# A change to a kernel

A Trainium2 kernel in Tile for eight cores. Each change is traced through the code before it is run; then its result is given, and at the end why.

## The inputs

From the reference program:

~~~python
D_MODEL = 1024
BATCH = 1
SEQ = 1024
DEPTH = 1
D_MIX = D_MODEL
GDN_HEADS = 4
GDN_HEAD_DIM = 128
GDN_WIDTH = GDN_HEADS * GDN_HEAD_DIM
POOL_WINDOWS = (2, 4, 8, 16)
POOL_GROUPS = len(POOL_WINDOWS)
POOL_WIDTH = D_MIX - GDN_WIDTH
POOL_GROUP_DIM = POOL_WIDTH // POOL_GROUPS
CONV_K = 4
CHUNK = 64
D_FF = ((8 * D_MODEL // 3 + 255) // 256) * 256
D_IN = 4 * GDN_WIDTH + 2 * GDN_HEADS + POOL_WIDTH
N_MOD = 9
EPS = 1e-6
kernel_name = "hybrid_gdn_pool_macaron_adaln"
_drawn_inputs = setup_float32
def setup_float32(seed: int = 0) -> dict:
    key = jax.random.key(0)
    ks = jax.random.split(key, 24)
    f32 = jnp.float32
    L, D = DEPTH, D_MODEL
    def nrm(k, shape, scale):
        return jax.random.normal(k, shape, f32) * scale
    def gain(k, shape):
        return 1.0 + 0.02 * jax.random.normal(k, shape, f32)
    dt = jnp.exp(jax.random.uniform(ks[11], (L, GDN_HEADS), f32, np.log(1e-3), np.log(1e-1)))
    return {
        "x": nrm(ks[0], (BATCH, SEQ, D), 1.0),
        "c": nrm(ks[1], (BATCH, D), 1.0),
        "w_ada": nrm(ks[2], (L, D, N_MOD * D), 0.5 * D ** -0.5),
        "b_ada": nrm(ks[3], (L, N_MOD * D), 0.01),
        "norm_ffn1": gain(ks[4], (L, D)),
        "ffn1_gate": nrm(ks[5], (L, D, D_FF), D ** -0.5),
        "ffn1_up": nrm(ks[6], (L, D, D_FF), D ** -0.5),
        "ffn1_down": nrm(ks[7], (L, D_FF, D), D_FF ** -0.5),
        "norm_mix": gain(ks[8], (L, D)),
        "w_in": nrm(ks[9], (L, D, D_IN), D ** -0.5),
        "conv_w": nrm(ks[10], (L, CONV_K, 3 * GDN_WIDTH), CONV_K ** -0.5),
        "a_log": jnp.log(jax.random.uniform(ks[12], (L, GDN_HEADS), f32, 1.0, 16.0)),
        "dt_bias": dt + jnp.log(-jnp.expm1(-dt)),
        "gdn_norm": gain(ks[13], (L, GDN_HEAD_DIM)),
        "pool_w": nrm(ks[14], (L, POOL_GROUPS, POOL_GROUP_DIM, POOL_GROUP_DIM), POOL_GROUP_DIM ** -0.5),
        "pool_scale": gain(ks[15], (L, POOL_WIDTH)),
        "w_out": nrm(ks[16], (L, D_MIX, D), D_MIX ** -0.5),
        "norm_ffn2": gain(ks[17], (L, D)),
        "ffn2_gate": nrm(ks[18], (L, D, D_FF), D ** -0.5),
        "ffn2_up": nrm(ks[19], (L, D, D_FF), D ** -0.5),
        "ffn2_down": nrm(ks[20], (L, D_FF, D), D_FF ** -0.5),
        "final_norm": gain(ks[21], (D,)),
    }
def setup_float32(seed=0):
    import zlib
    import numpy as np
    out = dict(_drawn_inputs(seed))
    spreads = {}
    factors = {'b_ada': 5.518,
     'norm_ffn1': 8.0,
     'norm_mix': 8.0,
     'a_log': 2.745,
     'gdn_norm': 38.744,
     'pool_scale': 28.714,
     'norm_ffn2': 40.699,
     'final_norm': 7.84}
    for name, (base, spread) in spreads.items():
        noise = np.random.default_rng([zlib.crc32(name.encode()), seed]).standard_normal(out[name].shape)
        drawn = base * np.exp(spread * noise) if base else spread * noise
        out[name] = __import__('jax').numpy.asarray(drawn.astype(out[name].dtype))
    for name, factor in factors.items():
        out[name] = (out[name] * factor).astype(out[name].dtype)
    return out
def setup_inputs():
    return {k: jnp.asarray(v).astype(jnp.bfloat16) for k, v in setup_float32(0).items()}
~~~

## The kernel

This version passes the check below. Parts that the changes do not touch are left out, as marked.

~~~python
import math
import concourse.bass as bass
from concourse import mybir
from concourse.libnrt import PhysicalAddress, get_dma_mask_from_physical, logical_to_physical_core_id
BF = mybir.dt.bfloat16
F32 = mybir.dt.float32
I32 = mybir.dt.int32
AF = mybir.ActivationFunctionType
ALU = mybir.AluOpType
AX = mybir.AxisListType
GROUPS = [list(range(8))]
ALL = ("core_a", "core_b", "hbm")
EPS = 1e-6
HL = 16
TE = 128 + HL
OW = 1026
# ... lines 17 to 19 left out
PRE = 132
# ... lines 21 to 37 left out
def _body(tc, nc, pid, ins, outs, cp, bp, aw, ap, wp, op, pp, pq):
    def bank(name, dtype=F32):
        return pp.tile([128, 512 if dtype == F32 else 1024], dtype, tag="bank", name=name)
    def bank2(name, dtype=F32):
        return pq.tile([128, 512 if dtype == F32 else 1024], dtype, tag="bank2", name=name)
    def H(t, h):
        return t[:, h * 128:(h + 1) * 128]
    def pv(t, n):
        return t.rearrange("p (h t) -> p h t", h=n)
    def W(name, shape, dtype, offset):
        return aw.tile(shape, dtype, name=name, offset=offset)
    def P(name, shape, dtype, offset):
        return ap.tile(shape, dtype, name=name, offset=offset)
    def exchange(out, in_, **kw):
        with tc.collective(replica_groups=GROUPS, shared_outs=[out], sems=1) as cc:
            (recv,) = cc.sems
            inc = cc.remote_dma_broadcast_einops(out, in_, remote_sem=recv, **kw)
            cc.wait_inc(recv, inc, acquire=[out])
    def dep(later, earlier, sync=True):
        tc.add_manual_dep(later.ins, earlier.ins.name, mybir.DependencyInfo(
            mybir.DependencyClass.Sync if sync else mybir.DependencyClass.NoSync, mybir.DependencyReason.DATA), reason="order")
# ... lines 59 to 64 left out
    def act_t(*a, **kw):
        ins_ = nc.scalar.activation(*a, **kw)
        dep(ins_, tab["load"], False)
        tab["users"].append(ins_)
        return ins_
# ... lines 70 to 132 left out
    ident = cp.tile([128, 128], BF, name="ident")
# ... lines 134 to 149 left out
    cs = cp.tile([128, 1], BF, name="cs")
# ... lines 151 to 155 left out
        ps = bank("ps_mod" + nm)
# ... lines 157 to 164 left out
    def modsum(lo, hi, every):
        i1 = nc.vector.tensor_reduce(modc[:, lo:hi], every[:].rearrange("p r f -> p f r"), axis=AX.X, op=ALU.add)
        nc.vector.tensor_tensor(modc[:, lo:hi], modc[:, lo:hi], vec[:, lo:hi], op=ALU.add)
        return i1
    sc = cp.tile([128, 3, 8], F32, name="sc")
    def scales(i, m, v):
        nc.vector.tensor_scalar(sc[:, i], modc[:, m * 8:m * 8 + 8], 1.0, None, op0=ALU.add)
        return nc.vector.tensor_tensor(sc[:, i], sc[:, i], vec[:, v:v + 8], op=ALU.mult)
    def warm(n, after=None, bk=None):
        ps = (bk or bank)("warm")
        mm = after
        for _ in range(n):
            m1 = nc.tensor.matmul(ps[:, 0:256], lhsT=ones[:], rhs=wsrc[:], start=True, stop=True)
            if mm is not None:
                dep(m1, mm, False)
            mm = m1
        return mm
# ... lines 182 to 193 left out
    def norm_half(hf):
        for i in range(hf * 4, hf * 4 + 4):
# ... lines 196 to 201 left out
            elif i % 2 == 0:
                i1 = nc.scalar.activation(junk[:], xt[:, i], AF.Square, accum_out=ss[:, i:i + 1])
                if hf == 1:
                    dep(i1, last["a"], False)
            else:
                i1 = nc.vector.scalar_tensor_tensor(junk[:], xt[:, i], 1.0, xt[:, i], op0=ALU.mult, op1=ALU.mult,
# ... lines 208 to 233 left out
    for _ in norm_half(0):
        pass
    lastv = last["v"]
    def gate_up(gt, ut, rhs, width, nm, place, recvs):
# ... lines 238 to 269 left out
        with tc.collective(replica_groups=GROUPS, shared_outs=[r_[:] for r_ in recvs], sems=3) as cc:
            sems = cc.sems
            incs = []
            for c in range(3):
                gate(c, 1)
                up(c, 1)
                incs.append(cc.remote_dma_broadcast_einops(recvs[c][:], acts[c][:], remote_sem=sems[c],
# ... lines 277 to 290 left out
    for _ in range(2):
# ... lines 292 to 306 left out
    tri = cp.tile([128, 128], BF, name="tri")
# ... lines 308 to 314 left out
    maskt = cp.tile([128, 128], F32, name="maskt")
# ... lines 316 to 327 left out
    lmask = cp.tile([128, 7, 128], BF, name="lmask")
# ... lines 329 to 334 left out
    flag = cp.tile([128, 1], F32, name="flag")
# ... lines 336 to 338 left out
    invc = cp.tile([128, 4, 128], F32, name="invc")
# ... lines 340 to 356 left out
    xoT = op.tile([128, 8, TE], BF, name="xoT")
    hm = cp.tile([128, 2, 8], F32, name="hm")
    everyb, _ = modpart(16, 40, "b", wadaA, 0)
# ... lines 360 to 362 left out
    dw = bp.tile([128, 8 * OW], BF, name="dw", tag="xt")
# ... lines 364 to 367 left out
        ps = bank2("ps_xo", BF)
# ... lines 369 to 371 left out
    ps = bank2("ps_xh", BF)
# ... lines 373 to 379 left out
    for c in range(2):
        for n, (g, r) in enumerate(KSTEPS[c]):
            for b, (j0, j1) in enumerate(JB):
                for j in range(j0, j1):
                    nc.tensor.matmul(dps[b][:, (j - j0) * TE:(j - j0 + 1) * TE],
                                     lhsT=wd1[:, g, j * 128:(j + 1) * 128], rhs=rc1[c][:, r, :],
                                     start=(c == 0 and n == 0 and j == j0), stop=False)
    x1T = op.tile([128, 8, TE], F32, name="x1T")
    for b, (j0, j1) in enumerate(JB):
        for j in range(j0, j1):
            for n, (g, r) in enumerate(KSTEPS[2]):
                nc.tensor.matmul(dps[b][:, (j - j0) * TE:(j - j0 + 1) * TE],
                                 lhsT=wd1[:, g, j * 128:(j + 1) * 128], rhs=rc1[2][:, r, :],
                                 start=False, stop=(j == j1 - 1 and n == 7))
        for j in range(j0, j1):
            nc.vector.scalar_tensor_tensor(x1T[:, j], dps[b][:, (j - j0) * TE:(j - j0 + 1) * TE], hm[:, 0, j:j + 1],
                                           xoT[:, j], op0=ALU.mult, op1=ALU.add)
    def norm_T(xT, w, si, shift, out, nm):
        ps = bank("ps_n" + nm)
        for j0, j1 in (JB if nm == "2" else [(0, 4), (4, 6), (6, 8)]):
            sq = wp.tile([128, 512], BF, name="sqn")
            nc.scalar.activation(sq[:, 0:(j1 - j0) * w], xT[:, j0:j1].rearrange("p j t -> p (j t)"), AF.Square)
            for j in range(j0, j1):
                mm = nc.tensor.matmul(ps[:, 0:w], lhsT=ones[:], rhs=sq[:, (j - j0) * w:(j - j0 + 1) * w], start=j == 0, stop=j == 7)
        last["nm"] = mm
        warm(12 if nm == "2" else 8, mm)
        rstd = op.tile([128, TE], F32, name="rstd")
        act_t(rstd[:, 0:w], ps[:, 0:w], AF.Ln, scale=1.0 / 1024, bias=epst[:])
        act_t(rstd[:, 0:w], rstd[:, 0:w], AF.Exp, scale=-0.5)
        for q in range(4):
            tmp = P("tmpn%d" % q, [128, 2, TE], F32, (20576 if nm == "2" else 32768) + 1152 * q)
            nc.vector.tensor_tensor(tmp[:, :, 0:w], xT[:, 2 * q:2 * q + 2], rstd[:, 0:w].unsqueeze(1).to_broadcast([128, 2, w]),
                                    op=ALU.mult)
            for j in range(2 * q, 2 * q + 2):
# ... lines 414 to 416 left out
                if j % 2 == 0:
                    last["na"] = nc.scalar.activation(out[:, j], t_, AF.Identity, bias=b_, scale=a_)
                    tab["users"].append(last["na"])
                elif j == 7:
                    last["nv"] = nc.vector.tensor_scalar(out[:, j], t_, a_, b_, op0=ALU.mult, op1=ALU.add)
                else:
                    nc.gpsimd.tensor_scalar(out[:, j], t_, a_, b_, op0=ALU.mult, op1=ALU.add)
    h2T = op.tile([128, 8, TE], BF, name="h2T")
    norm_T(x1T, TE, 1, 3, h2T, "2")
# ... lines 426 to 431 left out
    wadaB1 = dw[:, 6144:8192]
    wadaB2 = P("wadaB2", [128, 2048], BF, 41472)
    for q in range(2):
        load(wadaB1[:, q * 1024:(q + 1) * 1024], ins["w_ada"][0, :, 5120 + q * 1024:6144 + q * 1024])
    for q in range(2):
        load(wadaB2[:, q * 1024:(q + 1) * 1024], ins["w_ada"][0, :, 7168 + q * 1024:8192 + q * 1024])
# ... lines 438 to 452 left out
    for n, g in enumerate([16, 17, 18, 19, 20, 21, 0, 2, 4, 6]):
        wrow[g] = wda[:, n]
        held.append(load(wda[:, n], wdv2[:, g]))
    ps = bank2("ps_ba")
    for k in range(8):
        nc.tensor.matmul(ps[:, 0:8], lhsT=h2T[:, k, HL:TE], rhs=win[:, k, 2048:2056], start=k == 0, stop=k == 7)
    y = cp.tile([128, 8], F32, name="y")
    nc.vector.tensor_scalar(y[:, 0:4], ps[:, 0:4], -1.0, None, op0=ALU.mult)
    nc.vector.tensor_tensor(y[:, 4:8], ps[:, 4:8], dtb[:], op=ALU.add)
    ya = cp.tile([128, 8], F32, name="ya")
    nc.vector.scalar_tensor_tensor(ya[:], y[:], -1.0, y[:], op0=ALU.mult, op1=ALU.max)
    act_t(ya[:], ya[:], AF.Exp, scale=-1.0)
    act_t(ya[:], ya[:], AF.Ln, bias=onec[:])
    sp = cp.tile([128, 8], F32, name="sp")
    nc.vector.scalar_tensor_tensor(sp[:], y[:], 0.0, ya[:], op0=ALU.max, op1=ALU.add)
    gg = cp.tile([128, 4], F32, name="gg")
    nc.vector.tensor_tensor(gg[:], sp[:, 4:8], nega[:], op=ALU.mult)
    gh = cp.tile([128, 2, 4], BF, name="gh")
    nc.vector.tensor_copy(gh[:, 0], gg[:])
    nc.vector.tensor_tensor(gh[:, 1], gg[:], gh[:, 0], op=ALU.subtract)
    ghn = cp.tile([128, 2, 4], BF, name="ghn")
    nc.vector.tensor_scalar(ghn[:], gh[:], -1.0, None, op0=ALU.mult)
    table("exp_and_others")
    beta = cp.tile([128, 4], F32, name="beta")
    act_t(beta[:], sp[:, 0:4], AF.Exp, scale=-1.0)
    pre = P("pre", [128, 12, PRE], BF, 16384)
    def run(gen):
        for _ in gen:
            pass
    def project(ch, bk, ev=None):
        ps = bk("ps_pj%d" % ch)
        for m in range(2):
            for k in range(8):
                mm = nc.tensor.matmul(ps[:, m * PRE:(m + 1) * PRE], lhsT=win[:, k, (ch + m) * 128:(ch + m + 1) * 128],
                                 rhs=h2T[:, k, TE - PRE:TE], start=(m == 0 and k == 0), stop=(m == 1 and k == 7))
                if m * k < 7:
                    yield mm
        src = ps[:, 0:2 * PRE].rearrange("p (m t) -> p m t", t=PRE)
        nc.vector.tensor_scalar(pre[:, ch:ch + 2, 0:4], src[:, :, 0:4], flag[:], None, op0=ALU.mult)
        (ev or nc.scalar.copy)(pre[:, ch:ch + 2, 4:PRE], src[:, :, 4:PRE])
        yield mm
    conv_last = [None]
    def conv(ch, bk, dst, n):
        ps = bk("ps_cv%d" % ch)
        for h in range(n):
            for t in range(4):
                mm = nc.tensor.matmul(H(ps, h), lhsT=diag[:, t * 12 + ch + h], rhs=pre[:, ch + h, t + 1:t + 129],
                                      start=(h == 0 and t == 0), stop=(h == n - 1 and t == 3))
                if h < n - 1 or t < 3:
                    yield mm
        th = wp.tile([128, 512], F32, name="ri")
        act_t(th[:, 0:n * 128], ps[:, 0:n * 128], AF.Tanh, scale=0.5)
        conv_last[0] = nc.vector.scalar_tensor_tensor(dst, th[:, 0:n * 128], 1.0, ps[:, 0:n * 128], op0=ALU.add, op1=ALU.mult)
        yield mm
    kS = P("kS", [128, 512], BF, 24672)
    qS = P("qS", [128, 512], BF, 25696)
    vS = P("vS", [128, 512], BF, 26720)
    for p in range(2):
# ... lines 511 to 516 stand in the diff
    for n in range(2):
        nc.tensor.matmul(ps[:, 4:8], lhsT=ones[:], rhs=gh[:, n], start=n == 0, stop=n == 1)
    tt = cp.tile([128, 12], F32, name="tt")
# ... lines 520 to 530 stand in the diff
    rk2 = cp.tile([128, 4], F32, name="rk2")
    ssk = cp.tile([128, 4], F32, name="ssk")
# ... lines 533 to 555 stand in the diff
        dep(i1, actd[p])
        nc.vector.reciprocal(rk2[:, h2], ssk[:, h2])
# ... lines 558 to 580 stand in the diff
    for p in range(2):
        run(project(8 + 2 * p, bank2))
    cdi = P("cdi", [128, 4, 128], BF, 23648)
    for h in range(4):
        nc.gpsimd.tensor_scalar(cdi[:, h], ident[:], et[:, 4 + h:5 + h], 0.0, op0=ALU.mult, op1=ALU.add)
    def g_keys():
        bg = nc.vector.scalar_tensor_tensor(bege[:], brk2[:], -1.0, et[:, 0:4], op0=ALU.mult, op1=ALU.mult)
        dep(bg, lastDT, False)
        ps = bank2("ps_kn", BF)
        for h in range(4):
            mm = nc.tensor.transpose(H(ps, h), H(kS, h), ident[:])
            if h < 3:
                yield mm
        for h in range(4):
            nc.vector.tensor_scalar(kd[:, h], H(ps, h), et[:, 8 + h:9 + h], None, op0=ALU.mult)
            nc.scalar.activation(ruw[:, h, 128:256], H(ps, h), AF.Identity, scale=bege[:, h:h + 1])
        yield mm
    rka = cp.tile([128, 4], F32, name="rka")
# ... lines 599 to 605 stand in the diff
        nc.vector.scalar_tensor_tensor(rka[:], rka[:], 0.5, beta[:], op0=ALU.mult, op1=ALU.mult)
        ps = bank2("ps_vn", BF)
        for h in range(4):
            mm = nc.tensor.transpose(H(ps, h), H(vS, h), ident[:])
# ... lines 610 to 638 stand in the diff
    def g_pool(q):
        ps = bank2("ps_p")
        for m in range(2):
            for k in range(8):
                col = 2056 + (2 * q + m) * 128
                mm = nc.tensor.matmul(ps[:, m * TE:(m + 1) * TE], lhsT=win[:, k, col:col + 128],
                                      rhs=h2T[:, k, :], start=(m == 0 and k == 0), stop=(m == 1 and k == 7))
                if m * k < 7:
                    yield mm
        nc.scalar.copy(pT[:, 2 * q:2 * q + 2, :], ps[:, 0:2 * TE].rearrange("p (m t) -> p m t", t=TE))
        if q == 0:
            yield mm
            return
        i1 = nc.gpsimd.tensor_scalar(pT[:, :, 0:HL], pT[:, :, 0:HL], flag[:], 0.0, op0=ALU.mult, op1=ALU.add)
        dep(i1, lastl, False)
        cur = pT
        plv = [dw[:, 6144:7296].bitcast(F32).rearrange("p (g t) -> p g t", t=TE),
               xoT[:].rearrange("p k t -> p (k t)").bitcast(F32).rearrange("p (g t) -> p g t", t=TE)]
        lo = 0
        pooled = wp.tile([128, 512], F32, name="ri")[:].rearrange("p (g t) -> p g t", t=128)
        for lvl in range(4):
            sh = 1 << lvl
            nxt = plv[lvl % 2]
            lo += sh
            nc.gpsimd.tensor_tensor(nxt[:, lvl:4, lo:TE], cur[:, lvl:4, lo:TE], cur[:, lvl:4, lo - sh:TE - sh], op=ALU.add)
            nc.gpsimd.tensor_tensor(pooled[:, lvl], nxt[:, lvl, HL:TE], invc[:, lvl], op=ALU.mult)
# ... lines 665 to 696 stand in the diff
    chain = [None]
    def seq(mm):
# ... lines 699 to 706 stand in the diff
    u = op.tile([128, 4, 128], BF, name="u")
    wn = op.tile([128, 4, 128], BF, name="wn")
    send1 = op.tile([128, 8, 192], BF, name="send1")
    s1v = send1[:].rearrange("p (h t) c -> p h t c", t=2)
    YG = op.tile([128, 2, 512], BF, name="YG")
    V = P("V", [128, 4, 128], BF, 33280)
    evac = (nc.scalar.copy, nc.vector.tensor_copy)
    def y_step(b):
        psy = []
# ... lines 716 to 722 stand in the diff
            Y = wp.tile([128, 256], BF, name="Y%d" % p)
# ... lines 724 to 751 stand in the diff
            seq(nc.tensor.matmul(H(ps, m), lhsT=H(L6T, 2 * p + m), rhs=H(Dn[p], m), start=m == 0, stop=False))
# ... lines 753 to 759 stand in the diff
            seq(nc.tensor.matmul(H(ps, m), lhsT=ident[:], rhs=H(YG[:, p], 2 + m), start=m == 0, stop=False))
# ... lines 761 to 768 stand in the diff
    cc = cm.__enter__()
    sem1, sem2 = cc.sems
    for p in range(2):
        h2 = slice(2 * p, 2 * p + 2)
        pa, pb = bank("ps_A"), bank("ps_B")
        for m in range(2):
            seq(nc.tensor.matmul(H(pa, m), lhsT=ident[:], rhs=cdi[:, 2 * p + m], start=m == 0, stop=False))
        for m in range(2):
            seq(nc.tensor.matmul(H(pa, m), lhsT=V[:, 2 * p + m], rhs=ruw[:, 2 * p + m, 128:256], start=False, stop=m == 1))
        for m in range(2):
            seq(nc.tensor.matmul(H(pb, m), lhsT=V[:, 2 * p + m], rhs=ruw[:, 2 * p + m, 0:128], start=m == 0, stop=m == 1))
        bv = pb[:, 0:256].rearrange("p (s v) -> p s v", v=64)
        if p == 0:
            nc.vector.tensor_copy(s1v[:, h2, 0, 0:128], pv(pa[:, 0:256], 2))
            nc.vector.tensor_copy(s1v[:, h2, 1, 0:128], s1v[:, h2, 0, 0:128])
            nc.scalar.copy(send1[:, 0:4, 128:192], bv)
        else:
            for t in range(2):
# ... lines 787 to 802 stand in the diff
        for m in range(2):
            seq(nc.tensor.matmul(H(pw2, m), lhsT=H(DT[p], m), rhs=ruw[:, 2 * p + m, 128:256], start=m == 0, stop=m == 1))
        for m in range(2):
# ... lines 806 to 814 stand in the diff
    wps = []
    WB = [(0, 4), (4, 6), (6, 8)]
    def w_part(ms, b, after=None):
        for m in ms:
            for d in range(*WB[b]):
                mm = nc.tensor.matmul(H(wps[b], d - WB[b][0]), lhsT=wo[:, m, d * 128:(d + 1) * 128], rhs=mix[:, m],
                                      start=(d == WB[b][0] and m == 4), stop=(d == WB[b][1] - 1 and m == 3))
                if after is not None:
                    dep(mm, after, False)
                    after = mm
        return mm
    zg = P("zg", [128, 512], BF, 19552)
    pz = bank2("ps_z")
    psq = bank2("ps_Q")
    qp = P("qp", [128, 512], BF, 28768)
    def z_part(m, after, k0, n=4):
        for k in range(k0, k0 + n):
            mm = nc.tensor.matmul(H(pz, m), lhsT=win[:, k, 1536 + m * 128:1536 + (m + 1) * 128],
                                  rhs=h2T[:, k, HL:TE], start=(m == 0 and k == 0), stop=(m == 3 and k == 7))
            if after is not None:
                dep(mm, after, False)
                after = mm
        if m == 3 and k0 == 4:
            th = wp.tile([128, 512], F32, name="ri")
            act_t(th[:], pz[:], AF.Tanh, scale=0.5)
            nc.vector.scalar_tensor_tensor(zg[:], th[:], 1.0, pz[:], op0=ALU.add, op1=ALU.mult)
        return after
    def q_part(after, n):
        for h in range(4):
            if n == 0:
                mm = nc.tensor.matmul(H(psq, h), lhsT=ident[:], rhs=H(qdT, h), start=h == 0, stop=False)
            else:
                mm = nc.tensor.matmul(H(psq, h), lhsT=wn[:, h], rhs=H(inT, h), start=False, stop=h == 3)
            dep(mm, after, False)
            after = mm
        if n == 1:
            nc.scalar.copy(qp[:], psq[:])
            table("natural_log_exp_and_others")
        return after
    def pool_part(after):
        ps = bank2("ps_pw")
        for g in range(4):
            mm = nc.tensor.matmul(H(ps, g), lhsT=pw[:, g], rhs=pld[:, g], start=g == 0, stop=g == 3)
            dep(mm, after, False)
            after = mm
# ... lines 860 to 885 stand in the diff
        return recv1[:, c, 128:192]
    def apply(out, lt, rhs, add, start=True, stop=True):
        seq(nc.tensor.matmul(out, lhsT=ident[:], rhs=add, start=start, stop=False))
        seq(nc.tensor.matmul(out, lhsT=lt, rhs=rhs, start=False, stop=stop))
    def zf(m, k0):
        chain[0] = z_part(m, chain[0], k0)
    pA = bank("ps_A4", BF)
    seq(nc.tensor.transpose(pA[:, 0:128], RT(4), ident[:]))
    nc.scalar.copy(A4[:], pA[:, 0:128])
# ... lines 895 to 901 stand in the diff
    ps = bank("ps_C")
    seq(nc.tensor.matmul(ps[:, 128:256], lhsT=RT(5), rhs=A4[:], start=True, stop=False))
# ... lines 904 to 910 stand in the diff
    ps = bank("ps_C")
# ... lines 912 to 931 stand in the diff
    nc.vector.memset(epsq[:], 512.0 * EPS * EPS)
    og = wp.tile([128, 512], F32, name="ri")
    for p in range(2):
        pp_ = slice(p * 256, (p + 1) * 256)
        pso = bank("ps_o")
        for m in range(2):
            dep(nc.tensor.matmul(H(pso, m), lhsT=u[:, 2 * p + m], rhs=H(inT, 2 * p + m), start=m == 0, stop=False), prev, False)
        for m in range(2):
            h = 2 * p + m
            mm = nc.tensor.matmul(H(pso, m), lhsT=recv2[:, 2 * h:2 * h + 2].rearrange("p a b -> p (a b)"), rhs=H(qp, h),
                             start=False, stop=m == 1)
        if p == 0:
            for ld in held[0:3]:
                dep(ld, mm)
        sq = wp.tile([128, 256], BF, name="sqk")
        nc.scalar.activation(sq[:], pso[:, 0:256], AF.Square)
        ps = bank("ps_on")
        nc.tensor.matmul(ps[:, 0:256], lhsT=ones[:], rhs=sqq[:, pp_], start=True, stop=False)
        laston = nc.tensor.matmul(ps[:, 0:256], lhsT=ones[:], rhs=sq[:], start=False, stop=True)
        ro = wp.tile([128, 256], F32, name="dn")
        act_t(ro[:], ps[:, 0:256], AF.Ln, scale=1.0 / 128, bias=epsq[:])
        act_t(ro[:], ro[:], AF.Exp, scale=-0.5)
        nc.vector.scalar_tensor_tensor(og[:, pp_], pso[:, 0:256], gcol[:], zg[:, pp_], op0=ALU.mult, op1=ALU.mult)
        nc.vector.tensor_tensor(mix[:, 2 * p:2 * p + 2].rearrange("p h t -> p (h t)"), og[:, pp_], ro[:], op=ALU.mult)
    oall = bp.tile([128, 8 * OW], BF, name="oall", tag="xt")[:].rearrange("p (r d) -> p r d", d=OW)
# ... lines 957 to 963 stand in the diff
    for b in (0, 2, 1):
        mm = w_part((2, 3), b, mm)
        for d in range(*WB[b]):
            po = H(wps[b], d - WB[b][0])
            if b == 2:
                t_ = P("x2s%d" % d, [128, 128], F32, 23552 + 512 * d)
                nc.scalar.activation(t_[:], po, AF.Identity, scale=modc[:, 40 + d:41 + d])
                nc.gpsimd.tensor_tensor(x2T[:, d], t_[:], x1T[:, d, HL:TE], op=ALU.add)
            else:
                nc.vector.scalar_tensor_tensor(x2T[:, d], po, modc[:, 40 + d:41 + d], x1T[:, d, HL:TE],
                                               op0=ALU.mult, op1=ALU.add)
# ... lines 975 to 977 left out
    for q in range(2):
        ps = bank("ps_x2")
        for k in range(4):
            mm = nc.tensor.transpose(H(ps, k), x2T[:, 4 * q + k], identf[:])
            dep(mm, last["nm"], False)
        dep(nc.scalar.copy(x2n[:, q * 512:(q + 1) * 512], ps[:]), last["na"], False)
    hinc = [cc.remote_dma_broadcast_einops(hall[q][:], h3[:, 4 * q:4 * q + 4].rearrange("p k t -> p (k t)"),
                                           remote_sem=cc.sems[q], repeat="R p f -> S p R f") for q in range(2)]
# ... lines 986 to 992 left out
    for nm, wt, bk in (("g", gl, bank), ("u", ul, bank2)):
# ... lines 994 to 1003 left out
    for b, n in ((0, 4), (1, 2)):
        sg = wp.tile([128, 512], BF, name="sg")
        act_t(sg[:, 0:n * 128], lps["g", b][:, 0:n * 128], AF.Silu)
# ... lines 1007 to 1010 left out
    for k in range(8):
        dep(nc.vector.tensor_scalar(m8d[:, k], ident[:], hm[:, 1, k:k + 1], None, op0=ALU.mult), last["nv"], False)
    m8b = P("m8b", [128, 1024], F32, 28672)
    for q in range(2):
        ps = bank("ps_m8")
# ... lines 1016 to 1019 left out
    for n, g in enumerate([8, 10, 12, 14, 1, 3, 5, 7, 9, 11, 13, 15]):
        wrow[g] = wdb[:, n]
        ld = load(wdb[:, n], wdv2[:, g])
        if n < 3:
            dep(ld, gatemm)
    hv = [h_[:].rearrange("p r (k t) -> p r k t", t=128) for h_ in hall]
    dep(nc.gpsimd.memset(oall.rearrange("p r d -> p (r d)").bitcast(F32), 0.0), gatemm)
# ... lines 1027 to 1032 left out
    for c in range(2):
        for hf in range(2):
            pg, pu = bank("ps_g"), bank2("ps_u")
# ... lines 1036 to 1039 left out
            sg = wp.tile([128, 512], BF, name="sg")
            act_t(sg[:], pg[:], AF.Silu)
            nc.vector.tensor_tensor(act2[c][:, 4 * hf:4 * hf + 4].rearrange("p s t -> p (s t)"), sg[:], pu[:], op=ALU.mult)
        incs.append(cc.remote_dma_broadcast_einops(rc2[c][:], act2[c][:], remote_sem=sems[c], rearrange="R p S f -> S p R f"))
# ... lines 1044 to 1046 left out
    def route(arm, src, dst):
        base = arm.logical - arm.logical % 8
        a, b = (logical_to_physical_core_id(base + r, arm.node_id_4) for r in (src, dst))
        return PhysicalAddress.from_phys(b, node_id=arm.node_id_4), get_dma_mask_from_physical(a, b)
    def to_rank0(dst, src, sem):
        for arm in tc.SwitchCoreId([mybir.EngineType.Pool]):
            me = arm.logical % 8
            if me:
                to, mask = route(arm, me, 0)
                cc.remote_dma(dst(me), src, remote_sem=sem, pid=to.pnc, routing_id=to.rid, dma_engine_mask=mask)
    yps = [bank("ps_y%d" % q) for q in range(4)]
# ... lines 1058 to 1062 left out
    prev = None
    for q, a in ((0, 0), (1, 0), (0, 1), (1, 1), (2, 0), (2, 1), (3, 0), (3, 1)):
# ... lines 1065 to 1068 left out
        for n, (lt, g) in enumerate(st):
            mm = nc.tensor.matmul(yq, lhsT=lt, rhs=wrow[g][:, qs], start=(a == 0 and n == 0), stop=(a == 1 and n == 7))
            if n == 0 and prev is not None:
                dep(mm, prev, False)
        prev = mm
# ... lines 1074 to 1076 left out
        nc.vector.tensor_tensor(x3[:, qs], x3[:, qs], x2n[:, qs], op=ALU.add)
        junk = bank2("junk2")
        nc.scalar.activation(junk[:, 0:wq], x3[:, qs], AF.Square, accum_out=s2[:, q:q + 1])
        nc.vector.tensor_tensor(x3g[:, qs], x3[:, qs], fnb[:, qs], op=ALU.mult)
    rf = x3g[:, 1024:OW].bitcast(F32)
    nc.vector.tensor_reduce(rf, s2[:], axis=AX.X, op=ALU.add)
    act_t(rf, rf, AF.Ln, scale=1.0 / 1024, bias=epst[:])
    act_t(rf, rf, AF.Exp, scale=-0.5)
    for lo, hi in SENDS:
        to_rank0(lambda me: oall[:, me, lo:hi].bitcast(F32), x3g[:, lo:hi].bitcast(F32), sems[2])
# ... lines 1087 to 1098 left out
~~~

## The check

Each version is built for the chip and then run in the instruction-level simulator with its race detector on. The run must end, and the outputs must be finite and agree with the reference within bounds. A version can fail by a data race, a semaphore race, a deadlock, NaN or inf, wrong values, a read of memory that it has not written, or a refusal by the build. The simulator fills memory that was never written with NaN and refuses most reads of bytes that still belong to an earlier tile. Tile gives a tile its slot at its first write; tiles of one tag take their slots in the order in which the code first writes them, while other ready work may be reordered; a deadlock over slots is found when the kernel is built. The race detector takes semaphore waits and drains, with what follows from them, as order. Queue order serves between TensorE's matmuls and transposes, except in the row-tile case below; on another engine it does not order a compute instruction's write after an earlier compute instruction's read, whatever the distance. It also counts as data races, when nothing orders them, two engines on one PSUM bank and 32-partition quadrant, reads included; two matmuls from different row tiles of one tiling mode into one bank and quadrant; and two Pool instructions in which different Q7 cores both read or both write the same 16 partitions, the cores being counted from each operand's start partition. A wait on an engine's compute instruction covers its earlier compute instructions. Most reads of SBUF or PSUM bytes last written under another tensor's name are refused, padding included.

## Change 1, to the kernel above

~~~diff
--- before.py
+++ after.py
@@ -511,6 +511,19 @@
         run(project(4 + 2 * p, bank, nc.vector.tensor_copy))
     for p in range(2):
         run(conv(4 + 2 * p, bank, kS[:, p * 256:(p + 1) * 256], 2))
+    everyc = cp.tile([128, 8, 32], F32, name="everyc")
+    def g_mod():
+        n = 32
+        ps = bank2("ps_modc")
+        for j in range(n):
+            src = wadaB1[:, j * 128:(j + 1) * 128] if j < 16 else wadaB2[:, (j - 16) * 128:(j - 15) * 128]
+            mm = nc.tensor.matmul(ps[:, j:j + 1], lhsT=src, rhs=cs[:], start=True, stop=True)
+            if j < n - 1:
+                yield mm
+        partc = cp.tile([128, n], F32, name="partc")
+        nc.vector.tensor_copy(partc[:], ps[:, 0:n])
+        exchange(everyc[:], partc[:], repeat="R p f -> S p R f")
+        yield mm
     ps = bank2("ps_gc")
     for n in range(2):
         nc.tensor.matmul(ps[:, 0:4], lhsT=tri[:], rhs=gh[:, n], start=n == 0, stop=n == 1)
@@ -520,11 +533,13 @@
     nc.vector.tensor_copy(tt[:, 0:8], ps[:, 0:8])
     nc.vector.tensor_tensor(tt[:, 8:12], tt[:, 4:8], tt[:, 0:4], op=ALU.subtract)
     et = cp.tile([128, 12], F32, name="et")
-    act_t(et[:], tt[:], AF.Exp)
     bege = cp.tile([128, 4], F32, name="bege")
     decn = P("decn", [128, 512], BF, 21600)
     M = P("M", [128, 512], BF, 37376)
-    Lm = P("Lm", [128, 7, 512], BF, 30208)
+    Lm = P("Lm", [128, 6, 512], BF, 30208)
+    L6 = P("L6", [128, 512], BF, 36352)
+    def LV(b):
+        return L6 if b == 6 else Lm[:, b]
     kd = P("kd", [128, 4, 128], BF, 38400)
     ruw = P("ruw", [128, 4, 256], BF, 39424)
     brk2 = cp.tile([128, 4], F32, name="brk2")
@@ -533,23 +548,35 @@
     actd = []
     DT, Dn, psG = [None, None], [None, None], [None, None]
     idb = ident[:].unsqueeze(1).to_broadcast([128, 2, 128])
+    sqs, pdns = [], []
     for p in range(2):
+        sq = wp.tile([128, 256], BF, name="sqk")
+        sqs.append((sq, nc.scalar.activation(sq[:], kS[:, p * 256:(p + 1) * 256], AF.Square)))
         pdn = bank("ps_dn")
         for m in range(2):
             h = 2 * p + m
             for n in range(2):
                 nc.tensor.matmul(H(pdn, m), lhsT=gh[:, n, h:h + 1].to_broadcast([128, 128]), rhs=tri[:],
                                  start=m == 0 and n == 0, stop=False)
-                nc.tensor.matmul(H(pdn, m), lhsT=tri[:], rhs=ghn[:, n, h:h + 1].to_broadcast([128, 128]), start=False, stop=False)
             nc.tensor.matmul(H(pdn, m), lhsT=ident[:], rhs=masknb[:], start=False, stop=m == 1)
-        actd.append(act_t(decn[:, p * 256:(p + 1) * 256], pdn[:, 0:256], AF.Exp, scale=-1.0))
-        sq = wp.tile([128, 256], BF, name="sqk")
-        nc.scalar.activation(sq[:], kS[:, p * 256:(p + 1) * 256], AF.Square)
+        pdns.append(pdn)
         psG[p] = bank("ps_G")
         for m in range(2):
             nc.tensor.matmul(H(psG[p], m), lhsT=H(kS, 2 * p + m), rhs=H(kS, 2 * p + m), start=m == 0, stop=False)
         for m in range(2):
             nc.tensor.matmul(psG[p][:, 256 + m:257 + m], lhsT=H(sq, m), rhs=ones[:, 0:1], start=False, stop=m == 1)
+    for h in range(4):
+        ex = act_t(H(decn, h), H(pdns[h // 2], h % 2), AF.Exp, scale=-1.0, bias=tt[:, h:h + 1])
+        dep(ex, sqs[1][1], False)
+        if h % 2:
+            actd.append(ex)
+    act_t(et[:], tt[:], AF.Exp)
+    etb = cp.tile([128, 4], BF, name="etb")
+    nc.vector.tensor_copy(etb[:], et[:, 0:4])
+    def level(b, p, eng):
+        return eng.tensor_tensor(pv(LV(b)[:, p * 256:(p + 1) * 256], 2), pv(M[:, p * 256:(p + 1) * 256], 2),
+                                 lmask[:, b].unsqueeze(1).to_broadcast([128, 2, 128]), op=ALU.mult)
+    psl = [None, None]
     for p in range(2):
         h2 = slice(2 * p, 2 * p + 2)
         i1 = nc.vector.tensor_scalar(ssk[:, h2], psG[p][:, 256:258], 4.0 * EPS, None, op0=ALU.add)
@@ -558,23 +585,18 @@
         nc.vector.tensor_tensor(brk2[:, h2], rk2[:, h2], beta[:, h2], op=ALU.mult)
         for m in range(2):
             h = 2 * p + m
-            nc.vector.scalar_tensor_tensor(H(M, h), H(psG[p], m), brk2[:, h:h + 1], H(decn, h), op0=ALU.mult, op1=ALU.mult)
-    def level(b, p, eng):
-        return eng.tensor_tensor(pv(Lm[:, b, p * 256:(p + 1) * 256], 2), pv(M[:, p * 256:(p + 1) * 256], 2),
-                                 lmask[:, b].unsqueeze(1).to_broadcast([128, 2, 128]), op=ALU.mult)
-    psl = [None, None]
-    for p in range(2):
+            i2 = nc.vector.scalar_tensor_tensor(H(M, h), H(psG[p], m), brk2[:, h:h + 1], H(decn, h), op0=ALU.mult, op1=ALU.mult)
+            if p == 1 and m == 0:
+                dep(i2, dt0, False)
         level(0, p, nc.vector)
         psl[p] = bank("ps_L0", BF)
         for m in range(2):
             lastL0 = nc.tensor.transpose(H(psl[p], m), H(Lm[:, 0], 2 * p + m), ident[:])
-    for p in range(2):
         level(1, p, nc.vector)
         Dn[p] = wp.tile([128, 256], BF, name="Dn%d" % p)
         nc.vector.tensor_tensor(pv(Dn[p][:], 2), idb, pv(Lm[:, 0, p * 256:(p + 1) * 256], 2), op=ALU.subtract)
-    for p in range(2):
         DT[p] = wp.tile([128, 256], BF, name="DT%d" % p)
-        lastDT = nc.vector.tensor_tensor(pv(DT[p][:], 2), idb, pv(psl[p][:, 0:256], 2), op=ALU.subtract)
+        dt0 = lastDT = nc.vector.tensor_tensor(pv(DT[p][:], 2), idb, pv(psl[p][:, 0:256], 2), op=ALU.subtract)
     for b in range(2, 7):
         for p in range(2):
             lastl = level(b, p, nc.gpsimd)
@@ -599,7 +621,7 @@
     def g_values():
         rkb = cp.tile([128, 4], F32, name="rkb")
         nc.vector.tensor_scalar(rka[:].bitcast(I32), ssk[:].bitcast(I32), -0.5, float(0x5F3759DF), op0=ALU.mult, op1=ALU.add)
-        for _ in range(3):
+        for _ in range(2):
             nc.vector.tensor_tensor(rkb[:], rka[:], rka[:], op=ALU.mult)
             nc.vector.scalar_tensor_tensor(rkb[:], rkb[:], -0.5, ssk[:], op0=ALU.mult, op1=ALU.mult)
             nc.vector.scalar_tensor_tensor(rka[:], rkb[:], 1.5, rka[:], op0=ALU.add, op1=ALU.mult)
@@ -610,29 +632,18 @@
             if h < 3:
                 yield mm
         for h in range(4):
-            nc.scalar.activation(ruw[:, h, 0:128], H(ps, h), AF.Identity, scale=rka[:, h:h + 1])
+            nc.vector.tensor_scalar(ruw[:, h, 0:128], H(ps, h), rka[:, h:h + 1], None, op0=ALU.mult)
         yield mm
     L6T = P("L6T", [128, 512], BF, 37376)
+    nc.gpsimd.memset(L6T[:], 0.0)
     def g_last():
         ps = bank2("ps_L6", BF)
         for h in range(4):
-            mm = nc.tensor.transpose(H(ps, h), H(Lm[:, 6], h), ident[:])
+            mm = nc.tensor.transpose(H(ps, h), H(L6, h), ident[:])
             if h < 3:
                 yield mm
-        nc.scalar.activation(L6T[:], ps[:, 0:512], AF.Copy, scale=-1.0)
-        yield mm
-    everyc = cp.tile([128, 8, 32], F32, name="everyc")
-    def g_mod():
-        n = 32
-        ps = bank2("ps_modc")
-        for j in range(n):
-            src = wadaB1[:, j * 128:(j + 1) * 128] if j < 16 else wadaB2[:, (j - 16) * 128:(j - 15) * 128]
-            mm = nc.tensor.matmul(ps[:, j:j + 1], lhsT=src, rhs=cs[:], start=True, stop=True)
-            if j < n - 1:
-                yield mm
-        partc = cp.tile([128, n], F32, name="partc")
-        nc.vector.tensor_copy(partc[:], ps[:, 0:n])
-        exchange(everyc[:], partc[:], repeat="R p f -> S p R f")
+        nc.vector.tensor_scalar(L6T[0:64, :].rearrange("p (h t) -> p h t", t=128)[:, :, 64:128],
+                                ps[0:64, 0:512].rearrange("p (h t) -> p h t", t=128)[:, :, 64:128], -1.0, None, op0=ALU.mult)
         yield mm
     pT = P("pT", [128, 4, TE], F32, 27744)
     pld = dw[:, 7296:7808].rearrange("p (g t) -> p g t", t=128)
@@ -665,32 +676,22 @@
             cur = nxt
         nc.gpsimd.tensor_tensor(pld, pooled, pT[:, :, HL:TE], op=ALU.subtract)
         yield mm
-    egcb = P("egcb", [128, 512], BF, 20576)
     dect = P("dect", [128, 512], BF, 22624)
     def g_decay():
-        pgc = bank2("ps_gcb")
+        ps = bank2("ps_dT", BF)
         for h in range(4):
-            for n in range(2):
-                mm = nc.tensor.matmul(H(pgc, h), lhsT=gh[:, n, h:h + 1].to_broadcast([128, 128]), rhs=tri[:], start=n == 0, stop=n == 1)
-                if h * n < 3:
-                    yield mm
-        for p in range(2):
-            dn = wp.tile([128, 256], F32, name="dn")
-            for m in range(2):
-                h = 2 * p + m
-                nc.vector.scalar_tensor_tensor(H(dn, m), H(pgc, h), tt[:, h:h + 1], maskt[:], op0=ALU.subtract, op1=ALU.add)
-            act_t(dect[:, p * 256:(p + 1) * 256], dn[:], AF.Exp)
-        act_t(egcb[:], pgc[:], AF.Exp)
+            mm = nc.tensor.transpose(H(ps, h), H(decn, h), ident[:])
+            if h < 3:
+                yield mm
+        nc.vector.tensor_tensor(pv(dect[:], 4), pv(ps[:, 0:512], 4), ident[:].unsqueeze(1).to_broadcast([128, 4, 128]), op=ALU.add)
         yield mm
     def side():
         yield from g_mod()
         yield from g_pool(0)
+        yield from g_pool(1)
         yield from conv(8, bank2, vS[:], 4)
-        yield from g_pool(1)
         yield from g_keys()
         yield from g_last()
-        yield from g_values()
-        yield from g_decay()
         yield from project(0, bank2)
         yield from project(2, bank2)
     fill = side()
@@ -699,8 +700,12 @@
         if chain[0] is not None:
             dep(mm, chain[0], False)
         chain[0] = mm
+    pumped = [0]
+    def side_left():
+        return max(0, 32 + 32 + 16 + 8 - pumped[0])
     def pump(n):
         for _ in range(n):
+            pumped[0] += 1
             mm = next(fill, None)
             if mm is not None:
                 seq(mm)
@@ -716,7 +721,7 @@
         for p in range(2):
             ps = bank("ps_Y")
             for m in range(2):
-                seq(nc.tensor.matmul(H(ps, m), lhsT=H(Lm[:, b], 2 * p + m), rhs=H(DT[p], m), start=m == 0, stop=m == 1))
+                seq(nc.tensor.matmul(H(ps, m), lhsT=H(LV(b), 2 * p + m), rhs=H(DT[p], m), start=m == 0, stop=m == 1))
             psy.append(ps)
         Ys = []
         for p in range(2):
@@ -724,28 +729,37 @@
             nc.scalar.activation(Y[:], psy[p][:, 0:256], AF.Copy, scale=-1.0)
             Ys.append(Y)
         return Ys
+    def half(t, b, odd):
+        return t.rearrange("p (n two s) -> p n two s", two=2, s=1 << b)[:, :, odd, :]
+    def packed(t, b):
+        return t.rearrange("p (n s) -> p n s", s=1 << b)
+    def dt_step(pd, p, m, Y, b, start, stop):
+        o_ = packed(pd[:, m * 64:(m + 1) * 64], b)
+        if p == 1:
+            seq(nc.tensor.matmul(o_, lhsT=ident[:], rhs=half(H(DT[p], m), b, 1), start=start, stop=False))
+        seq(nc.tensor.matmul(o_, lhsT=H(Dn[p], m), rhs=half(H(Y, m), b, 1), start=start and p == 0, stop=stop))
+    def dt_new(pd, p, b):
+        new = half(DT[p][:], b, 1)
+        if p == 0:
+            return nc.vector.tensor_tensor(new, packed(pd[:, 0:128], b), new, op=ALU.add)
+        return nc.scalar.copy(new, packed(pd[:, 0:128], b))
     for b in range(1, 6):
         Ys = y_step(b)
-        pump(22 if b == 1 else 7)
+        pump(20 if b == 1 else 7)
         for p in range(2):
             pd = bank("ps_D")
             for m in range(2):
-                seq(nc.tensor.matmul(H(pd, 2 + m), lhsT=ident[:], rhs=H(Dn[p], m), start=m == 0, stop=False))
+                dt_step(pd, p, m, Ys[p], b, m == 0, False)
             for m in range(2):
-                seq(nc.tensor.matmul(H(pd, m), lhsT=H(Dn[p], m), rhs=H(Ys[p], m), start=False, stop=False))
-            for m in range(2):
-                seq(nc.tensor.matmul(H(pd, 2 + m), lhsT=H(Ys[p], m), rhs=H(Dn[p], m), start=False, stop=m == 1))
-            old = DT[p]
-            DT[p] = wp.tile([128, 256], BF, name="DT%d" % p)
-            def new_dt():
-                nc.vector.tensor_tensor(DT[p][:], pd[:, 0:256], old[:], op=ALU.add)
+                o_ = packed(pd[:, 128 + m * 64:192 + m * 64], b)
+                seq(nc.tensor.matmul(o_, lhsT=ident[:], rhs=half(H(Dn[p], m), b, 0), start=False, stop=False))
+                seq(nc.tensor.matmul(o_, lhsT=H(Ys[p], m), rhs=half(H(Dn[p], m), b, 0), start=False, stop=m == 1))
             if b < 5:
-                new_dt()
-            Dn[p] = wp.tile([128, 256], BF, name="Dn%d" % p)
-            evac[p](Dn[p][:], pd[:, 256:512])
+                dt_new(pd, p, b)
+            (nc.vector.tensor_copy, nc.scalar.copy)[p](half(Dn[p][:], b, 0), packed(pd[:, 128:256], b))
             if b == 5:
-                new_dt()
-        pump(22 if b == 1 else 8)
+                dt_new(pd, p, b)
+        pump(14 if b == 1 else 4)
     for p in range(2):
         ps = bank("ps_YG")
         for m in range(2):
@@ -753,7 +767,9 @@
         for m in range(2):
             seq(nc.tensor.matmul(H(ps, 2 + m), lhsT=H(Dn[p], m), rhs=kd[:, 2 * p + m], start=False, stop=m == 1))
         evac[p](YG[:, p], ps[:])
-    pump(6)
+    pump(side_left())
+    for mm in g_values():
+        seq(mm)
     for p in range(2):
         ps = bank("ps_V")
         for m in range(2):
@@ -761,8 +777,7 @@
         for m in range(2):
             seq(nc.tensor.matmul(H(ps, m), lhsT=H(YG[:, p], m), rhs=H(YG[:, p], 2 + m), start=False, stop=m == 1))
         evac[p](V[:, 2 * p:2 * p + 2], pv(ps[:, 0:256], 2))
-    Ys = y_step(6)
-    pump(4)
+    pump(6)
     recv1 = P("recv1", [128, 8, 192], BF, 41472)
     recv2 = P("recv2", [128, 8, 64], BF, 44544)
     cm = tc.collective(replica_groups=GROUPS, shared_outs=[recv1[:], recv2[:]], sems=2)
@@ -787,16 +802,22 @@
                 nc.scalar.copy(s1v[:, h2, t, 0:128], pv(pa[:, 0:256], 2))
             nc.vector.tensor_copy(send1[:, 4:8, 128:192], bv)
     inc1 = cc.remote_dma_broadcast_einops(recv1[:], send1[:], remote_sem=sem1, rearrange="R p S f -> S p R f")
+    Ys = y_step(6)
+    pump(1000)
     for p in range(2):
         pd = bank("ps_D")
         for m in range(2):
-            seq(nc.tensor.matmul(H(pd, m), lhsT=H(Dn[p], m), rhs=H(Ys[p], m), start=m == 0, stop=m == 1))
-        old = DT[p]
-        DT[p] = wp.tile([128, 256], BF, name="DT%d" % p)
-        nc.vector.tensor_tensor(DT[p][:], pd[:, 0:256], old[:], op=ALU.add)
-    pump(1000)
+            dt_step(pd, p, m, Ys[p], 6, m == 0, m == 1)
+        dt_new(pd, p, 6)
+    for mm in g_decay():
+        seq(mm)
     for mm in conv(0, bank2, qS[:], 4):
         seq(mm)
+    pe = bank("ps_eg")
+    for h in range(4):
+        seq(nc.tensor.matmul(H(pe, h), lhsT=etb[:, h:h + 1].to_broadcast([128, 128]), rhs=ident[:], start=h == 0, stop=h == 3))
+    qdT = P("qdT", [128, 512], BF, 21600)
+    nc.vector.tensor_tensor(qdT[:], qS[:], pe[:], op=ALU.mult)
     for p in range(2):
         h2 = slice(2 * p, 2 * p + 2)
         pu, pw2 = bank("ps_u1"), bank("ps_w1")
@@ -806,9 +827,6 @@
             seq(nc.tensor.matmul(H(pu, m), lhsT=H(DT[p], m), rhs=ruw[:, 2 * p + m, 0:128], start=m == 0, stop=m == 1))
         nc.vector.tensor_copy(wn[:, h2], pv(pw2[:, 0:256], 2))
         nc.scalar.copy(u[:, h2], pv(pu[:, 0:256], 2))
-    lastcv = chain[0]
-    qdT = P("qdT", [128, 512], BF, 21600)
-    nc.vector.tensor_tensor(qdT[:], qS[:], egcb[:], op=ALU.mult)
     mix = op.tile([128, 8, 128], BF, name="mix")
     gcol = cp.tile([128, 1], F32, name="gcol")
     nc.vector.tensor_scalar(gcol[:], vec[:, 100:101], 0.5, None, op0=ALU.mult)
@@ -860,26 +878,13 @@
         for g in range(4):
             nc.scalar.activation(mix[:, 4 + g], H(ps, g), AF.Identity, scale=vec[:, 96 + g:97 + g])
         return after
-    prev = z_part(0, lastcv, 0, 4)
-    ps = bank2("ps_KQ")
-    for h in range(4):
-        mm = nc.tensor.matmul(H(ps, h), lhsT=H(kS, h), rhs=H(qS, h), start=h == 0, stop=h == 3)
-        dep(mm, prev, False)
-        prev = mm
-    inT = P("inT", [128, 512], BF, 37376)
-    nc.vector.tensor_tensor(inT[:], ps[:], dect[:], op=ALU.mult)
-    sqq = P("sqq", [128, 512], BF, 27744)
-    nc.scalar.activation(sqq[:], qS[:], AF.Square, scale=0.128)
-    dep(modsum(40, 72, everyc), conv_last[0], False)
-    scales(2, 7, 88)
     S = P("S", [128, 8, 64], BF, 30208)
     nc.vector.memset(S[:, 0], 0.0)
     A4 = P("A4", [128, 128], BF, 31232)
     c45 = P("c45", [128, 320], BF, 31488)
     c456 = P("c456", [128, 192], BF, 32128)
-    chain[0] = z_part(0, prev, 4, 4)
     cc.wait_inc(sem1, inc1, acquire=[recv1[:]])
-    nc.gpsimd.tensor_copy(S[:, 1], recv1[:, 0, 128:192])
+    nc.scalar.copy(S[:, 1], recv1[:, 0, 128:192])
     def RT(c):
         return recv1[:, c, 0:128]
     def RB(c):
@@ -895,7 +900,9 @@
     ps = bank("ps_S")
     apply(ps[:, 0:64], RT(1), RB(0), RB(1))
     nc.vector.tensor_copy(S[:, 2], ps[:, 0:64])
-    zf(1, 0)
+    pkq = bank2("ps_KQ")
+    for h in range(4):
+        seq(nc.tensor.matmul(H(pkq, h), lhsT=H(kS, h), rhs=H(qS, h), start=h == 0, stop=h == 3))
     ps = bank("ps_S")
     apply(ps[:, 0:64], RT(2), S[:, 2], RB(2))
     nc.vector.tensor_copy(S[:, 3], ps[:, 0:64])
@@ -904,7 +911,7 @@
     seq(nc.tensor.matmul(ps[:, 0:128], lhsT=A4[:], rhs=RT(5), start=False, stop=False))
     apply(ps[:, 256:320], RT(5), RB(4), RB(5), start=False)
     nc.scalar.copy(c45[:], ps[:, 0:320])
-    zf(1, 4)
+    zf(0, 0)
     ps = bank("ps_S")
     apply(ps[:, 0:64], RT(3), S[:, 3], RB(3))
     nc.vector.tensor_copy(S[:, 4], ps[:, 0:64])
@@ -912,20 +919,24 @@
     seq(nc.tensor.matmul(ps[:, 0:128], lhsT=c45[:, 128:256], rhs=RT(6), start=True, stop=False))
     apply(ps[:, 128:192], RT(6), c45[:, 256:320], RB(6), start=False)
     nc.scalar.copy(c456[:], ps[:, 0:192])
-    zf(2, 0)
+    zf(0, 4)
     ps = bank("ps_S")
     apply(ps[:, 0:64], RT(4), S[:, 4], RB(4), stop=False)
     apply(ps[:, 64:128], c45[:, 0:128], S[:, 4], c45[:, 256:320], start=False, stop=False)
     apply(ps[:, 128:192], c456[:, 0:128], S[:, 4], c456[:, 128:192], start=False)
     nc.vector.tensor_copy(S[:, 5:8].rearrange("p c v -> p (c v)"), ps[:, 0:192])
-    zf(2, 4)
-    zf(3, 0)
-    zf(3, 4)
+    inT = P("inT", [128, 512], BF, 37376)
+    nc.vector.tensor_tensor(inT[:], pkq[:], dect[:], op=ALU.mult)
+    sqq = P("sqq", [128, 512], BF, 27744)
+    nc.scalar.activation(sqq[:], qS[:], AF.Square, scale=0.128)
+    for m in range(1, 4):
+        zf(m, 0)
+        zf(m, 4)
+    dep(modsum(40, 72, everyc), conv_last[0], False)
+    scales(2, 7, 88)
     prev = pool_part(q_part(q_part(chain[0], 0), 1))
     inc2 = cc.remote_dma_broadcast_einops(recv2[:], S[:], remote_sem=sem2, rearrange="R p S f -> S p R f")
     wps.extend([bank2("ps_w%d" % b) for b in range(3)])
-    for b in range(3):
-        prev = w_part((4, 5, 6, 7), b, prev)
     cc.wait_inc(sem2, inc2, acquire=[recv2[:]])
     cm.__exit__(None, None, None)
     epsq = cp.tile([128, 1], F32, name="epsq")
@@ -957,7 +968,8 @@
     hall = [W("hall%d" % q, [128, 8, 512], BF, 8192 * q) for q in range(2)]
     cm = tc.collective(replica_groups=GROUPS, shared_outs=[hall[0][:], hall[1][:]], sems=2)
     cc = cm.__enter__()
-    warm(12, laston)
+    for b in range(3):
+        laston = w_part((4, 5, 6, 7), b, laston)
     for b in range(3):
         mm = w_part((0, 1), b)
     x2T = P("x2T", [128, 8, 128], F32, 16384)
~~~

### Trace

1. Hunks in diff order.
 - `g_mod` and `everyc` move up, text unchanged.
 - `Lm` shrinks to six levels (30208 to 36352), and `L6` is a separate 1024 B tile at 36352; `LV(b)` selects between them.
 - The decay loop drops the `ghn` matmuls. The row term becomes `bias=tt[:, h:h + 1]`, both `sqk` squares come first, and `etb` is new.
 - The loops for M, level 0, level 1, Dn and DT are fused over p, with `dep(i2, dt0, False)`.
 - `g_values` makes two Newton steps and evacuates on VectorE.
 - `L6T` (37376) is zeroed by Pool; `g_last` writes only rows 0:64, columns 64:128 of each head.
 - `g_decay` transposes `decn`; `egcb` goes away.
 - `side()` loses `g_values` and `g_decay`, and `g_pool(1)` precedes `conv(8)`.
 - `pumped` and `side_left()` are new; the pump counts become 20/7 and 14/4.
 - DT and Dn are updated in place by halves.
 - After YG, `pump(side_left())` and `g_values` are run. Level 6 moves after the first broadcast, `pe` is new, and `qdT` moves up.
 - KQ, z, inT, modsum and the first `w_part` calls are reordered.

2. Decay loop. `pdn[i,j]` is now gc[j] plus mask, and `Exp` with `scale=-1.0, bias=tt[:, h:h + 1]` gives exp(gc[i] − gc[j] − mask), the old value. `tt` is copied from `ps_gc` above, before the first read. Banks are first written in the order pdn0, psG0, pdn1, psG1, psl0, psl1. The sixth needs pdn0's slot, which is free after the exps for h=0 and h=1. Those wait only for the ScalarE square of the second kS half, and that square needs no later bank. No cycle appears.

3. Fused M loop. At p=1, m=0 `i2` follows `dt0`, which is DT[0]'s subtraction. It needs psl0 and not psG1, so the edge points backwards. `dt0` is set at the end of trip p=0, before its only use.

4. Space and the L6T memset. Lm at 30208 plus 6144 ends at 36352; L6 ends at 37376; M ends at 38400. L6T shares M's bytes. Every reader of M, the Pool levels 2 to 6 included, is traced before `nc.gpsimd.memset(L6T[:], 0.0)`, and Tile's release of M covers them. Level 6 has rows 64:128 and columns 0:64, so its transpose lies in rows 0:64, columns 64:128, exactly the part that `g_last` writes. The rest is memset zero.

5. In-place halves at b=1: `half` gives [128, 32, 2] per head, and `packed` of 64 columns gives the same shape. At b=6 it is [128, 1, 64] on both sides. DT − DT·Lᵀ·DT changes only odd-half columns, and D − D·L·D only even-half ones, so the skipped columns are unchanged. For p=1 the ident matmul opens the bank (`start=start`) and the second has `start and p == 0`, False. For p=0 the Dn matmul opens it. Later regions find clear bits, which the Trainium skill's PSUM page says are overwritten by a matmul without `first_mm`. At p=0 both reads of pd are VectorE's, at p=1 both are ScalarE's.

6. Does the pump still trace each side producer before its consumer? Yields per generator:
 - `g_mod`: 31 + 1 = 32.
 - `g_pool(0)`: m=0 yields 8, m=1 yields for k=0..6, then 1; total 16. `g_pool(1)`: 16.
 - `conv(8, bank2, vS[:], 4)`: 15 + 1 = 16.
 - `g_keys`: 3 + 1 = 4. `g_last`: 4.
 Cumulative: 32, 48, 64, 80, 84, 88. This agrees with `32 + 32 + 16 + 8` in `side_left`.

7. Pumps before the YG loop. Trip b=1: 20 + 14 = 34. Trip b=2: 7 + 4, total 45. Trip b=3: 56; b=4: 67; last trip b=5: 78. `y_step`, `dt_step` and `dt_new` contain no pump. At 78 the generator stands inside `conv(8)`, two yields short of its end at 80. `g_keys` has not been entered, and neither has `g_last`. The old counts were 44 + 4·15 = 104, beyond 88, so there both generators had finished.

8. What does the YG loop read? `lhsT=H(L6T, 2 * p + m), rhs=H(Dn[p], m)` and then `lhsT=H(Dn[p], m), rhs=kd[:, 2 * p + m]`. The only write of `kd` is in `g_keys`: `nc.vector.tensor_scalar(kd[:, h], H(ps, h), et[:, 8 + h:9 + h], None, op0=ALU.mult)`, run by the 84th `next`. The call that would reach it, `pump(side_left())` with 88 − 78 = 10, stands after both YG trips and their `evac`. So in code order `kd` (38400 to 39424) is read under a name that nothing has written.

9. Could Tile's reordering repair this? Dependencies follow the order in which instructions are traced. The kd write comes later, so it is taken as a write after that read, not as its source. The lines between the declaration of `kd` and YG are all printed and hold no other write. The question ends in a failure on every schedule. The bytes at 38400 are unwritten or belong to an earlier tile.

10. L6T in the same loop is written, but only by the memset. Its product would be zero and V would lose the level-6 term; wrong values would follow if the kd read went unnoticed.

11. Remaining places.
 - `ruw[:, :, 128:256]` and `ruw[:, :, 0:128]` are read after `pump(side_left())` and `g_values`, both traced by then. vS is written at yield 80, before `g_values`.
 - `pump(6)` and `pump(1000)` finish the projections (32 yields) before `conv(0)`.
 - `decn` is transposed in `g_decay` before `qdT` takes the same offset 21600.
 - `dect` adds `ident`, which needs masknb to cover the diagonal; masknb's lines are left out.
 - `etb` broadcast against `ident` gives et[j] in every row, written before use; qdT multiplies one PSUM and one SBUF operand, which is legal on VectorE.
 - `rka` with two Newton steps has relative error of about 5e-6, enough for bf16.
 - `w_part((4, 5, 6, 7), …)` still precedes `(0, 1)`, so each bank still opens at m=4.

12. Weighing. The certain fault met first is the YG matmul's read of `kd` six pump steps before its writer is traced. The stale-zero L6T comes with it but yields only finite wrong numbers. The unseen diagonal of masknb is merely possible and later. The forecast is a refused read of memory that was never written or still belongs to another tile.

Verdict before the run: it reads memory that it has not written, or goes out of bounds (chance of passing: 4 in 100).

### Result

The version read memory that it had not written, or went out of bounds.

~~~text
concourse.bass_interp.WorkerFailure: Worker process crashed during simulation: 1 (exit code 1), 2 (exit code 1), 3 (exit code 1), 4 (exit code 1), 5 (exit code 1), 6 (exit code 1), 7 (exit code 1), 8 (exit code 1)
Worker 1 raised RuntimeError: Attempt to read data for sbuf tensor kd_1149 (id: 118) accessed memory that's potentially conflicting with
- wadaA_130 (line 50, id: 8)
(The other workers' errors are in this exception's `raised`, and on stderr.)
~~~

## Trying a fix

Steps 7 and 8 found this. The refused read of `kd_1149`, over bytes that the message gives to `wadaA_130`, is the YG matmul's. The misplaced line is `pump(side_left())`; moving it ahead of the YG loop supplies `kd` and also the L6T of step 10.

~~~diff
--- before.py
+++ after.py
@@ -761,4 +761,5 @@
                 dt_new(pd, p, b)
         pump(14 if b == 1 else 4)
+    pump(side_left())
     for p in range(2):
         ps = bank("ps_YG")
@@ -768,5 +769,4 @@
             seq(nc.tensor.matmul(H(ps, 2 + m), lhsT=H(Dn[p], m), rhs=kd[:, 2 * p + m], start=False, stop=m == 1))
         evac[p](YG[:, p], ps[:])
-    pump(side_left())
     for mm in g_values():
         seq(mm)
~~~

After 78 pump steps the moved call takes ten more, reaching 88: `conv(8)`, `g_keys` and `g_last` are then traced whole, so kd and L6T are written before YG. The total stays 88, `g_values` keeps its place, and no new bytes are claimed. The last side bank is evacuated before YG. The remaining risk is a later fault that this read hid, in the reordered level 6, `qdT` or the mask's diagonal. Chance of passing: 85 in 100.

The patched version passed the check.

The run confirms that the YG operands are written once the ten remaining side steps come first; the patched version was not run on a chip. The patch cures the fault and keeps every hunk of the change, but those ten steps no longer stand between the YG evacuations and `g_values`. By the counts, moving `g_keys` and `g_last` ahead of `conv(8)` in `side()` would also put both writes before YG, at steps 68 and 72 of the 78; that was not run. The pass does not test the move's parts alone.

## Why change 1 failed

The deciding rule is the check's: most reads of bytes that still belong to an earlier tile are refused, and the YG matmul's read of `kd` is one of these. A generator's write counts only from the `next` that traces it. Before the change, 44 + 4·15 = 104 pumps covered the 88 yields, so both `g_keys` and `g_last` were traced whole before YG.

A chip would be harmed too, though that was not run: the code multiplies old `wadaA` bytes into YG, and from there into V and the values sent.

The trace in hindsight. Steps 6 to 8 decided it. Recounted, these hold, and the result bears out step 9's answer that reordering does not supply the write.

Step 2 is false in "Those wait only for the ScalarE square": the exps also wait for `pdn`'s matmuls and for `tt`. None of these needs a later tile of that tag, so its conclusion stands. Its five slots for `bank` rest on left-out lines, as does step 4's placing of level 6, which depends on `lmask`; step 11 says so itself of `masknb`.

The second fault, step 10's `L6T` holding only zeros, is absent from the patched version: `g_last` ends at yield 88, and all 88 now come before YG.

To carry over. When a change alters the order or the yields of a generator of side work, its pump counts, or the place of a pump or of a reader, count the yields that stand before each buffer's write. The pumps made before the first line that reads the buffer must exceed that number.
